# A change to a kernel

A Trainium2 kernel in raw Bass. Each change is traced through the code before it is run; then its result is given, and at the end why.

## The inputs

From the reference program:

~~~python
D_MODEL = 1024
BATCH = 1
SEQ = 512
DEPTH = 2
N_MIXERS = 2
MEM_LEN = 256
EPS = 1e-6
HG_HEADS = 8
HG_DIM = D_MODEL // HG_HEADS
HG_WIDTH = HG_HEADS * HG_DIM
HG_CHUNK = 64
GM_CHUNK = 128
GM_GROUPS = 8
GM_WIDTH = 2 * D_MODEL
GM_GROUP_DIM = GM_WIDTH // GM_GROUPS
XA_HEADS = 4
XA_DIM = D_MODEL // XA_HEADS
XA_WIDTH = XA_HEADS * XA_DIM
D_FF = 2816
N_HGRN = (DEPTH + 1) // 2
N_GMLP = DEPTH // 2
HG_IN = 4 * HG_WIDTH + XA_WIDTH
GM_IN = 2 * GM_WIDTH + XA_WIDTH
kernel_name = "hybrid_hgrn2_gmlp_memory_macaron"
_drawn_inputs = setup_inputs
def setup_inputs(seed: int = 0) -> dict:
    key = jax.random.key(seed)
    ks = iter(jax.random.split(key, 32))
    def nrm(shape, scale):
        return jax.random.normal(next(ks), shape, jnp.float32) * scale
    def gain(shape):
        return 1.0 + nrm(shape, 0.05)
    return {
        "x": nrm((BATCH, SEQ, D_MODEL), 1.0),
        "mem": nrm((BATCH, MEM_LEN, D_MODEL), 1.0),
        "mem_norm": gain((D_MODEL,)),
        "lb_logits": nrm((DEPTH + 1, HG_WIDTH), 0.1),
        "ffn1_norm": gain((DEPTH, D_MODEL)),
        "ffn1_w_in": nrm((DEPTH, D_MODEL, 2 * D_FF), D_MODEL ** -0.5),
        "ffn1_w_out": nrm((DEPTH, D_FF, D_MODEL), D_FF ** -0.5),
        "mix_norm": gain((DEPTH, D_MODEL)),
        "mem_w_kv": nrm((DEPTH, D_MODEL, 2 * XA_WIDTH), D_MODEL ** -0.5),
        "hgrn_w_in": nrm((N_HGRN, D_MODEL, HG_IN), D_MODEL ** -0.5),
        "hgrn_gnorm": gain((N_HGRN, HG_DIM)),
        "hgrn_w_out": nrm((N_HGRN, HG_WIDTH + XA_WIDTH, D_MODEL), (HG_WIDTH + XA_WIDTH) ** -0.5),
        "gmlp_w_in": nrm((N_GMLP, D_MODEL, GM_IN), D_MODEL ** -0.5),
        "gmlp_ln_g": gain((N_GMLP, GM_WIDTH)),
        "gmlp_ln_b": nrm((N_GMLP, GM_WIDTH), 0.02),
        "gmlp_w_s": nrm((N_GMLP, GM_GROUPS, GM_CHUNK, GM_CHUNK), GM_CHUNK ** -0.5),
        "gmlp_b_s": 1.0 + nrm((N_GMLP, GM_GROUPS, GM_CHUNK), 0.1),
        "gmlp_w_out": nrm((N_GMLP, GM_WIDTH + XA_WIDTH, D_MODEL), (GM_WIDTH + XA_WIDTH) ** -0.5),
        "ffn2_norm": gain((DEPTH, D_MODEL)),
        "ffn2_w_in": nrm((DEPTH, D_MODEL, 2 * D_FF), D_MODEL ** -0.5),
        "ffn2_w_out": nrm((DEPTH, D_FF, D_MODEL), D_FF ** -0.5),
        "final_norm": gain((D_MODEL,)),
    }
def setup_inputs(seed=0):
    import zlib
    import numpy as np
    out = dict(_drawn_inputs(seed))
    spreads = {}
    factors = {'mem_norm': 8.0,
     'lb_logits': 49.357,
     'gmlp_ln_g': 18.53,
     'gmlp_ln_b': 46.871,
     'hgrn_gnorm': 5.54,
     'gmlp_b_s': 6.622,
     'ffn2_norm': 6.035}
    for name, (base, spread) in spreads.items():
        noise = np.random.default_rng([zlib.crc32(name.encode()), seed]).standard_normal(out[name].shape)
        drawn = base * np.exp(spread * noise) if base else spread * noise
        out[name] = __import__('jax').numpy.asarray(drawn.astype(out[name].dtype))
    for name, factor in factors.items():
        out[name] = (out[name] * factor).astype(out[name].dtype)
    return out
~~~

## The kernel

This version passes the check below. Parts that the changes do not touch are left out, as marked.

~~~python
from contextlib import ExitStack
import numpy as np
import concourse.bass as bass
from concourse import mybir
from concourse.alu_op_type import AluOpType as ALU
F32 = mybir.dt.float32
F32R = mybir.dt.float32r
I32 = mybir.dt.int32
ACT = mybir.ActivationFunctionType
AX_X = mybir.AxisListType.X
P = 128
EPS = 1e-6
D = 1024
DB = D // P
T = 512
MEM = 256
MB = MEM // P
FF = 2816
FB = FF // P
HEADS = 8
CHUNK = 64
NCH = T // CHUNK
TB = T // P
GW = 2048
GB = GW // P
GROUPS = 8
XH = 4
# ... lines 28 to 38 stand in the diff
assert NROWS <= P
class Phase:
    quad = 0
    group = 0
    def __init__(self, units, groups):
        self.q0, self.g0 = Phase.quad, Phase.group
# ... lines 45 to 50 left out
def hybrid_trunk(nc, a, out):
# ... lines 52 to 54 left out
    for kind, units, groups in (("ffn_in", 44, 44), ("ffn_out", 24, 8), ("hgrn_in", 40, 40), ("hgrn_out", 16, 8),
                                ("ffn_in", 44, 44), ("ffn_out", 24, 8), ("ffn_in", 44, 44), ("ffn_out", 24, 8),
                                ("gmlp_in", 40, 40), ("gmlp_out", 24, 8), ("ffn_in", 44, 44), ("ffn_out", 24, 8)):
# ... lines 58 to 66 left out
    OUT_ROWS = {"ffn_out": [(0, 0, 8), (8, 8, 8), (16, 16, FB - 16)],
# ... lines 68 to 73 left out
    with ExitStack() as ctx:
        def sb(name, shape, dt=F32):
            return ctx.enter_context(nc.sbuf_tensor(name, shape, dt))
        sems = {}
        def sem(name):
            if name not in sems:
# ... lines 80 to 88 stand in the diff
        rstd = sb("rstd", [P, T])
        sq = sb("sq", [P, 2, T])
        tmp = sb("tmp", [P, 6, T])
        pair = sb("pair", [P, 2, T])
        bs_all = sb("bs_all", [P, GROUPS, P])
        q_row = sb("q_row", [P, P])
        small = sb("small", [P, 96])
        with nc.sbuf_tensor("h_hi", [P, DB, T], F32R) as h_hi, nc.sbuf_tensor("h_lo", [P, DB, T], F32R) as h_lo:
# ... lines 97 to 99 left out
        with nc.sbuf_tensor("act_hi", [P, 24, T], F32R) as act_hi, nc.sbuf_tensor("act_lo", [P, 24, T], F32R) as act_lo:
            pass
        work = sb("work", [P, 48, T])
        acc = [ctx.enter_context(nc.psum_tensor(f"acc{i}", [P, T], F32)) for i in range(LANES)]
        mix = [ctx.enter_context(nc.psum_tensor(f"mix{i}", [P, T], F32)) for i in range(4)]
        sq_sum, sq_one = sq[:, 0, :], sq[:, 1, :]
        mem_hi = act_hi[:, 0:4, :].rearrange("p b (k m) -> p (b k) m", k=2)
        mem_lo = act_lo[:, 0:4, :].rearrange("p b (k m) -> p (b k) m", k=2)
        mem_raw = work[:, 40:44, :].rearrange("p b t -> p (b t)").rearrange("p (mb c) -> p mb c", mb=MB)
        mem_g = work[:, 44:48, :].rearrange("p b (k m) -> p (b k) m", k=2)
        mem_junk = work[:, 36:38, :].rearrange("p b t -> p (b t)")
        x_raw = work[:, 16:24, :].rearrange("p b t -> p (b t)").rearrange("p (tb c) -> p tb c", tb=TB)
        vec_rows = work[:, 38, 0:P]
        def f32(ap):
            return ap.bitcast(F32)
        def loop(eng, lo, hi, body):
            if hi - lo == 1:
                body(lo)
            else:
                with eng.Fori(lo, hi) as it:
# ... lines 120 to 127 stand in the diff
        acc_read = sem("acc_read")
        xg_ready, h_hi_ready, h_lo_ready = sem("xg_ready"), sem("h_hi_ready"), sem("h_lo_ready")
        sq_ready, sq_sum_ready = sem("sq_ready"), sem("sq_sum_ready")
        ss_done, var_ready, std_ready, rstd_ready = (sem("ss_done"), sem("var_ready"), sem("std_ready"),
# ... lines 132 to 134 left out
        class Attention:
# ... lines 136 to 142 left out
            def load(self, pool):
                pool.wait_ge(unit_done, LANES * self.ph.q0)
# ... lines 145 to 242 left out
        class Hgrn:
# ... lines 244 to 254 left out
            def tensor(self, pe, h, j, finish):
# ... lines 256 to 276 left out
                if j == 1:
                    pe.wait_ge(sem("khat_t_ready"), n + 1)
                    pe.wait_ge(sem("v_t_ready"), n + 1)
                    for c in range(NCH - 1):
                        half, cols = slice(CHUNK * (c % 2), CHUNK * (c % 2 + 1)), pairs[c // 2]
                        bank = mix[3 * (c % 2)]
# ... lines 283 to 310 left out
                        dve.scalar_tensor_tensor(tmp[:, 5, :], mix[1][:], vecs[:, ROWS["hgrn_gnorm"]:ROWS["hgrn_gnorm"] + 1],
                                                 tmp[:, 5, :], ALU.mult, ALU.mult).then_inc(sem("o_scaled"), 1)
# ... lines 313 to 318 left out
                                          ALU.subtract).then_inc(sem("o_lo"), 1)
# ... lines 320 to 359 left out
                                           ALU.add).then_inc(sem("b_ready"), 1)
                    dve.wait_ge(sem("b_ready"), h + 1)
# ... lines 362 to 402 left out
                            act.wait_ge(sem("o_lo"), n)
                        act.activation(tmp[:, 4, :], mix[1][:], ACT.Square).then_inc(sem("o_squared"), 1)
                    if own:
                        act.wait_ge(sem("b_ready"), h + 1)
# ... lines 407 to 410 left out
            def pool(self, pool, h, j, own, mixer, finish):
# ... lines 412 to 426 left out
                if j == 1 and own:
# ... lines 428 to 431 left out
                    pool.tensor_tensor(self.q, tmp[:, 0, :], tmp[:, 1, :], ALU.mult).then_inc(sem("q_ready"), 1)
                if j == 2 and own:
                    pool.wait_ge(sem("f_exp"), h + 1)
                    stand_alone(pool)
                    pool.tensor_scalar(tmp[:, 3, :], tmp[:, 3, :], 1.0, None, ALU.add).then_inc(sem("f_den"), 1)
                    pool.wait_ge(sem("f_ready"), h + 1)
                    stand_alone(pool)
                    pool.tensor_scalar(self.k, tmp[:, 3, :], -1.0, 1.0, ALU.mult, ALU.add).then_inc(sem("k_ready"), 1)
                if j == 3 and own:
# ... lines 441 to 445 left out
                    pool.tensor_tensor(self.qdec, self.q, self.eb, ALU.mult).then_inc(sem("qdec_ready"), 1)
                    pool.wait_ge(sem("enb_ready"), h + 1)
                    pool.tensor_tensor(self.kinv, self.k, self.enb, ALU.mult).then_inc(sem("qdec_ready"), 1)
                    pool.wait_ge(sem("rest_exp"), h + 1)
                    pool.tensor_tensor(self.khat, self.k, tmp[:, 2, :], ALU.mult).then_inc(sem("khat_ready"), 1)
# ... lines 451 to 463 stand in the diff
                pool.affine_select(out=self.w_raw, in_=self.w_raw, compare_op=ALU.is_ge, fill=0.0, base=0,
                                   pattern=[[0, GROUPS], [-1, P]], channel_multiplier=1).then_inc(sem("ws_masked"), 1)
            def setup_tensor(self, pe, s):
# ... lines 467 to 567 left out
                dve.scalar_tensor_tensor(q_row[:], self.row_sums[:, g, :], vecs[:, bass.ds(ROWS["gmlp_ln_b"] + m, 1)],
                                         bs_all[:, g, :], ALU.mult, ALU.add).then_inc(sem("q_row_ready"), 1)
# ... lines 570 to 579 left out
            def mix_pool(self, pool, bt, j):
# ... lines 581 to 584 left out
                pool.tensor_tensor(t, t, work[:, 24 + m, :], ALU.mult).then_inc(sem("mix_prod"), 1)
            def mix_scalar(self, act, bt, j):
                m = LANES * bt + j
                act.wait_ge(sem("mix_prod"), m + 1)
                act.activation(act_hi[:, m, :], tmp[:, 4 + j % 2, :], ACT.Copy).then_inc(sem("mix_hi"), 1)
        v_stats_sb = sb("v_stats_sb", [P, TB, 4, 6])
        in_phases = [i for i, (kind, _) in enumerate(phases) if kind.endswith("_in")]
        mixes = {}
        for i, (kind, ph) in enumerate(phases):
            if kind == "hgrn_in":
                mixes[i] = (Attention(0, ph, 0, 24), Hgrn(ph))
            if kind == "gmlp_in":
                mixes[i] = (Attention(1, ph, 24, 32), Gmlp(ph))
# ... lines 598 to 607 stand in the diff
                return bass.ds(block * P, P)
            for layer in range(2):
                def kv_body(it, fresh=False):
                    for j in range(LANES):
                        load(4 * layer + it, j, kv_w[layer][:, :, cols(LANES * it + j)], fresh=fresh)
# ... lines 613 to 616 left out
            for kind, ph in phases:
# ... lines 618 to 640 left out
                else:
                    w = (ffn_w[n_ffn] if kind == "ffn_out" else hgrn_w if kind == "hgrn_out" else gmlp_w)[1]
                    rows = OUT_ROWS[kind]
# ... lines 644 to 649 left out
            out_v = out[0].rearrange("(tb p) c -> p tb c", p=P)
            for tb in range(TB):
                sp.wait_ge(sem("rows_by_vector" if tb % 2 == 0 else "rows_by_scalar"), tb // 2 + 1)
                sp.dma_start(out_v[:, tb, :], out_rows[:, tb, :]).then_inc(sem("stored"), 16)
            sp.wait_ge(sem("stored"), 16 * TB)
# ... lines 655 to 711 stand in the diff
            kv_turn(7, 3)
            h_parts = [(h_hi[:, k, :], h_lo[:, k, :]) for k in range(DB)]
            def in_unit(ph, s, it, j, first=False):
                def each(i):
                    pe.wait_ge(h_lo_ready, DB * s + i + 1)
                pe.wait_ge(acc_read, ph.g0 + LANES * it + j - 3)
                unit(ph.q0 + it, j, h_parts, acc[j][:], True, True, each if first and j == 0 else None)
                if first and j == 0:
                    if s == 0:
                        pe.wait_ge(sem("v_staged"), 32)
                    pe.wait_ge(sq_sum_ready, DB * (s + 1))
                    pe.matmul(mix[3][:], ones[:], sq_sum, start=True, stop=True).then_inc(ss_done, 1)
            s = n_ffn = 0
            for i, (kind, ph) in enumerate(phases):
# ... lines 726 to 765 left out
                else:
                    rows = OUT_ROWS[kind]
# ... lines 768 to 777 left out
                                        pe.wait_ge(sem("o_lo"), k + 1)
# ... lines 779 to 788 left out
                    def turn_out(it, g):
                        for gg in ([g - 1] if g else []) + ([g] if g == LANES - 1 else []):
                            m_ = LANES * it + gg
# ... lines 792 to 814 left out
            pe.wait_ge(sq_sum_ready, DB * (s + 1))
            pe.wait_ge(acc_read, Phase.group)
            for tb in range(TB):
                m = pe.matmul(acc[0][:, tb:tb + 1], sq_sum[:, tb * P:(tb + 1) * P], ones[:, 0:1], start=True, stop=True)
# ... lines 819 to 872 stand in the diff
            def h_rest(s, m_, t):
                dve.wait_ge(h_hi_ready, DB * s + m_ + 1)
                dve.tensor_tensor(h_lo[:, m_, :], t, f32(h_hi[:, m_, :]), ALU.subtract).then_inc(h_lo_ready, 1)
            def kv_body(it, first=False):
                def take(j):
                    dve.wait_ge(unit_done, LANES * it + j + 1)
# ... lines 879 to 896 stand in the diff
                dve.wait_ge(std_ready, s + 1)
                dve.reciprocal(rstd[:], rstd[:]).then_inc(rstd_ready, 1)
                dve.wait_ge(rstd_ready, s + 1)
            s = n_ffn = 0
            for i, (kind, ph) in enumerate(phases):
                if kind == "ffn_in":
# ... lines 903 to 906 left out
                    def body(it, first=False):
                        f0 = FB * n_ffn + 2 * it
                        def gate(j):
                            dve.wait_ge(unit_done, LANES * (ph.q0 + it) + j + 1)
                            dve.tensor_tensor(tmp[:, j, :], acc[j][:], rstd[:], ALU.mult).then_inc(acc_read, 1)
                        def up(j):
                            gate(j)
                            dve.wait_ge(acc_read, ph.g0 + LANES * it + j + 1)
                            dve.wait_ge(silu_done, f0 + j // 2 + 1)
                            dve.tensor_tensor(tmp[:, j, :], tmp[:, j, :], tmp[:, j - 1, :], ALU.mult).then_inc(prod_done, 1)
                        def rest(j):
                            f = 2 * it + j // 2
# ... lines 919 to 925 stand in the diff
                        gate(0)
                        lo(ph.q0 + it, 3)
                        up(1)
# ... lines 929 to 934 stand in the diff
                    loop(dve, 1, FB // 2, body)
# ... lines 936 to 985 stand in the diff
                    loop(dve, 2, 4, u_body)
                else:
                    rows = OUT_ROWS[kind]
                    nr = len(rows)
# ... lines 990 to 992 left out
                    def body(it, beside=None, last=False):
                        def take(g):
                            m_, t = LANES * it + g, tmp[:, 4 + g % 2, :]
                            dve.wait_ge(unit_done, LANES * (ph.q0 + nr * it + nr - 1) + g + 1)
                            dve.scalar_tensor_tensor(x[:, m_, :], acc[g][:], scale, x[:, m_, :], ALU.mult,
                                                     ALU.add).then_inc(acc_read, 1)
                            dve.wait_ge(acc_read, ph.g0 + m_ + 1)
                            if final and m_ >= 2:
                                dve.wait_ge(sem("out_turned"), m_ - 1)
                            gained(s, m_, t)
                            if not final:
# ... lines 1004 to 1015 stand in the diff
                        def beside(u):
                            if u < LANES:
                                hg.vector(dve, HEADS, u, False, True, True)
                            if u == LANES:
                                hg.vector(dve, HEADS + 1, 0, False, False, True)
# ... lines 1021 to 1040 left out
            dve.tensor_scalar(fin, acc[0][:, 0:TB], 1.0 / D, EPS, ALU.mult, ALU.add).then_inc(var_ready, 1)
            dve.wait_ge(std_ready, s + 1)
            dve.reciprocal(fin, fin).then_inc(rstd_ready, 1)
            dve.wait_ge(rstd_ready, s + 1)
            dve.wait_ge(sem("out_staged"), DB)
            for tb in (0, 2):
                dve.tensor_scalar(out_rows[:, tb, :], out_rows[:, tb, :], fin[:, tb:tb + 1], None,
# ... lines 1048 to 1071 stand in the diff
            def kv_body(it, first=False):
                def take(q, j, first):
# ... lines 1074 to 1095 stand in the diff
            s = n_ffn = 0
            for i, (kind, ph) in enumerate(phases):
                if kind == "ffn_in":
                    def body(it, first=False):
                        f0 = FB * n_ffn + 2 * it
                        def silu(j):
                            act.wait_ge(acc_read, ph.g0 + LANES * it + j + 1)
                            act.activation(tmp[:, j, :], tmp[:, j, :], ACT.Silu).then_inc(silu_done, 1)
# ... lines 1104 to 1110 stand in the diff
                        silu(0)
                        hi(ph.q0 + it, 3)
# ... lines 1113 to 1152 stand in the diff
                            if j == 1:
# ... lines 1154 to 1168 stand in the diff
                    loop(act, 2, 4, u_body)
                else:
                    nr = len(OUT_ROWS[kind])
                    s += 1
                    final = s == len(in_phases)
                    def body(it, beside=None, last=False):
                        def take(g):
                            m_, t = LANES * it + g, tmp[:, 4 + g % 2, :]
                            if not final:
                                h_top(s, m_, t)
                            else:
                                act.wait_ge(sem("out_turned"), m_ + 1)
                                act.activation(out_rows[:, :, m_ * P:(m_ + 1) * P],
                                               mix[g][:].rearrange("p (tb c) -> p tb c", tb=TB),
# ... lines 1183 to 1195 stand in the diff
                    if kind == "hgrn_out":
                        hg = mixes[i - 1][1]
                        def beside(u):
# ... lines 1199 to 1219 left out
            for tb in (1, 3):
                act.activation(out_rows[:, tb, :], out_rows[:, tb, :], ACT.Copy,
                               scale=fin[:, tb:tb + 1]).then_inc(sem("rows_by_scalar"), 1)
        @block.gpsimd
# ... lines 1224 to 1237 stand in the diff
            pool.memset(small[:, 40:41], EPS).then_inc(sem("consts"), 1)
            mask, restart = pair[:, 0, :].bitcast(I32), pair[:, 1, :]
            pool.memset(mask, 1).then_inc(sem("masks"), 1)
# ... lines 1241 to 1251 left out
            def squares(s, m_, source, count):
                pool.wait_ge(source, count)
                if not (type(m_) is int and m_ == 0 and s == 0):
                    pool.wait_ge(sq_sum_ready, DB * s + m_)
                pool.tensor_tensor(sq_one, x[:, m_, :], x[:, m_, :], ALU.mult).then_inc(sq_ready, 1)
                pool.wait_ge(sq_ready, DB * s + m_ + 1)
                pool.tensor_tensor(sq_sum, sq_sum, sq_one, ALU.add).then_inc(sq_sum_ready, 1)
            def store_k(q, j):
                pool.wait_ge(acc_read, LANES * q + j + 1)
                stand_alone(pool)
                pool.dma_start(k_scratch[LANES * q + j], tmp[:, j, 0:MEM]).then_inc(sem(f"k_stored{j}"), 16)
            def store_v(q, j):
# ... lines 1264 to 1274 stand in the diff
                    if j:
                        store_v(it, j - 1)
            kv_body(0, first=True)
            loop(pool, 1, 8, kv_body)
            store_v(7, 3)
            s = 0
            for i, (kind, ph) in enumerate(phases):
                if kind == "hgrn_in":
# ... lines 1283 to 1291 left out
                    loop(pool, 2, HEADS, body)
                    for j in range(LANES):
                        hg.pool(pool, HEADS, j, False, True, True)
                    hg.pool(pool, HEADS + 1, 0, False, False, True)
# ... lines 1296 to 1307 stand in the diff
                    if kind == "gmlp_out":
                        pool.wait_ge(sem("mix_lo"), GB)
                    pool.memset(sq_sum, 0.0).then_inc(sem("sq_zeroed"), 1)
                    pool.wait_ge(sem("sq_zeroed"), s)
                    def body(it):
                        for g in range(LANES):
                            m_ = LANES * it + g
# ... lines 1315 to 1331 left out
    for i, (shape, dtype) in enumerate(_OUTS):
# ... lines 1333 to 1337 left out
~~~

## The check

Each version is built for the chip and then run in the instruction-level simulator with its race detector on. The run must end, and the outputs must be finite and agree with the reference within bounds. A version can fail by a data race, a semaphore race, a deadlock, NaN or inf, wrong values, a read of memory that it has not written, or a refusal by the build. The simulator fills memory that was never written with NaN and refuses most reads of bytes that still belong to an earlier tile.

## Change 1, to the kernel above

~~~diff
--- before.py
+++ after.py
@@ -28,11 +28,11 @@
 XSCALE = 256 ** -0.5
 KU = 8
 LANES = 4
+VECTORS = (("mem_norm", DB), ("ffn1_norm", 2 * DB), ("mix_norm", 2 * DB), ("ffn2_norm", 2 * DB),
+           ("final_norm", DB), ("lb_logits", 3 * DB), ("hgrn_gnorm", 1), ("gmlp_ln_g", GB), ("gmlp_ln_b", GB))
 ROWS = {}
 _at = 0
-for _name, _n in (("mem_norm", DB), ("ffn1_norm", 2 * DB), ("mix_norm", 2 * DB), ("ffn2_norm", 2 * DB),
-                  ("final_norm", DB), ("lb_logits", 3 * DB), ("hgrn_gnorm", 1), ("gmlp_ln_g", GB),
-                  ("gmlp_ln_b", GB)):
+for _name, _n in VECTORS:
     ROWS[_name] = _at
     _at += _n
 NROWS = _at
@@ -80,9 +80,10 @@
                 sems[name] = ctx.enter_context(nc.semaphore(name))
             return sems[name]
         x = sb("x", [P, DB, T])
-        raw = sb("raw", [P, LANES, KU, P])
-        w_hi = sb("w_hi", [P, 2, KU, P], F32R)
-        w_lo = sb("w_lo", [P, 2, KU, P], F32R)
+        with nc.sbuf_tensor("raw", [P, LANES, KU, P], F32) as raw:
+            pass
+        w_lo = sb("w_lo", [P, LANES, KU, P], F32R)
+        w_hi = sb("w_hi", [P, LANES, KU, P], F32R)
         ident = sb("ident", [P, P])
         ones = sb("ones", [P, P])
         vecs = sb("vecs", [P, NROWS])
@@ -120,8 +121,11 @@
                     body(it)
         def stand_alone(eng):
             eng.sem_inc(sem("wait_passed"), 1)
-        def nxt(q, j):
-            return (q, j + 1) if j + 1 < LANES else (q + 1, 0)
+        def ahead(q, j):
+            return (q, j + 2) if j + 2 < LANES else (q + 1, j - 2)
+        def blocks_ahead(kind, r, g):
+            rows = OUT_ROWS[kind]
+            return rows[(r + (g >= 2)) % len(rows)][2]
         w_loaded = [sem(f"w_loaded{j}") for j in range(LANES)]
         w_hi_ready, w_lo_ready = sem("w_hi_ready"), sem("w_lo_ready")
         unit_done = sem("unit_done")
@@ -451,13 +455,14 @@
         class Gmlp:
             def __init__(self, phase):
                 self.ph = phase
-                self.w_raw = work[:, 14:16, :].rearrange("p b (k s) -> p (b k) s", s=P)
+                self.w_raw = pair[:].rearrange("p b (k s) -> p (b k) s", s=P)
                 self.w_turned = pair[:].rearrange("p b (k s) -> p (b k) s", s=P)
                 self.row_sums = sq[:].rearrange("p b (k s) -> p (b k) s", s=P)
                 self.mean_var = small[:, 48:56].rearrange("p (n z) -> p n z", z=2)
                 self.v_rstd = small[:, 56:60]
             def setup_pool(self, pool):
-                pool.wait_ge(unit_done, LANES * self.ph.q0)
+                pool.wait_ge(sem("o_lo"), HEADS)
+                pool.wait_ge(sem("b_ready"), HEADS)
                 pool.dma_start(self.w_raw, a["gmlp_w_s"][0].rearrange("g t s -> t g s")).then_inc(sem("ws_loaded"), 16)
                 pool.dma_start(bs_all[:], a["gmlp_b_s"][0:1].to_broadcast([P, GROUPS, P])).then_inc(sem("bs_loaded"), 16)
                 pool.wait_ge(sem("ws_loaded"), 16)
@@ -598,10 +603,11 @@
         block = ctx.enter_context(nc.Block())
         @block.sync
         def _(sp):
-            sp.dma_start(mem_raw, a["mem"][0].rearrange("(mb p) c -> p mb c", p=P)).then_inc(sem("mem_loaded"), 16)
+            for mb in range(MB):
+                sp.dma_start(mem_raw[:, mb, :], a["mem"][0, mb * P:(mb + 1) * P, :]).then_inc(sem(f"mem_loaded{mb}"), 16)
             def load(q, j, src, nkb=KU, fresh=False):
                 if not fresh:
-                    sp.wait_ge(w_lo_ready, LANES * q + j - 3)
+                    sp.wait_ge(unit_done, LANES * q + j - 3)
                     stand_alone(sp)
                 sp.dma_start(raw[:, j, 0:nkb, :], src).then_inc(w_loaded[j], 16)
             def cols(block):
@@ -655,57 +661,64 @@
         @block.tensor
         def _(pe):
             pe.wait_ge(sem("consts"), 4)
-            pe.wait_ge(sem("rows_loaded"), 16 * 9)
-            pe.transpose(mix[3][:, 0:NROWS], vec_rows[0:NROWS, :], ident[0:NROWS, 0:NROWS]).then_inc(sem("vecs_turned"), 1)
-            pe.wait_ge(sem("mem_normed"), MB)
-            for kb in range(DB):
-                if kb == 6:
-                    pe.wait_ge(sem("vecs_ready"), 1)
-                for mb in range(MB):
+            for mb in range(MB):
+                pe.wait_ge(sem(f"mem_loaded{mb}"), 16)
+                for kb in range(DB):
                     m = pe.transpose(mix[kb // 2][:, (kb % 2) * MEM + mb * P:(kb % 2) * MEM + (mb + 1) * P],
                                      mem_raw[:, mb, kb * P:(kb + 1) * P], ident[:])
-                if kb % 2:
-                    m.then_inc(sem("mem_turned"), 1)
-            pe.wait_ge(sem("x_loaded"), 16)
-            for m_ in range(DB):
-                if m_ == LANES:
-                    pe.wait_ge(sem("mem_gained"), DB)
-                bank = acc[m_] if m_ < LANES else mix[m_ - LANES]
+                    if mb == MB - 1 and kb % 2:
+                        m.then_inc(sem("mem_turned"), 1)
+            pe.wait_ge(sem("rows_loaded"), 16 * 9)
+            pe.transpose(acc[2][:, 0:NROWS], vec_rows[0:NROWS, :], ident[0:NROWS, 0:NROWS]).then_inc(sem("vecs_turned"), 1)
+            pe.wait_ge(sem("mem_rstd_wide"), MB)
+            for mb in range(MB):
+                m = pe.matmul(acc[3][:, mb * P:(mb + 1) * P], tmp[:, 5, mb * P:(mb + 1) * P], ident[:], start=True,
+                              stop=True)
+            m.then_inc(sem("mem_rstd_row"), 1)
+            def turn_x(u):
+                if u == 0:
+                    pe.wait_ge(sem("x_loaded"), 16)
+                if u >= 2:
+                    pe.wait_ge(sem("x_ready"), u - 1)
                 for tb in range(TB):
-                    m = pe.transpose(bank[:, tb * P:(tb + 1) * P], x_raw[:, tb, m_ * P:(m_ + 1) * P], ident[:])
+                    m = pe.transpose(mix[2 + u % 2][:, tb * P:(tb + 1) * P], x_raw[:, tb, u * P:(u + 1) * P], ident[:])
                 m.then_inc(sem("x_turned"), 1)
             def unit(q, j, operands, bank, start, stop, each=None):
                 pe.wait_ge(w_lo_ready, LANES * q + j + 1)
-                w = j % 2
                 last = len(operands) - 1
                 for i, (hi, lo) in enumerate(operands):
                     if each:
                         each(i)
-                    pe.matmul(bank, w_hi[:, w, i, :], hi, start=(start and i == 0), stop=False)
-                    pe.matmul(bank, w_hi[:, w, i, :], lo, start=False, stop=False)
-                    m = pe.matmul(bank, w_lo[:, w, i, :], hi, start=False, stop=(stop and i == last))
+                    pe.matmul(bank, w_hi[:, j, i, :], hi, start=(start and i == 0), stop=False)
+                    pe.matmul(bank, w_hi[:, j, i, :], lo, start=False, stop=False)
+                    m = pe.matmul(bank, w_lo[:, j, i, :], hi, start=False, stop=(stop and i == last))
                 m.then_inc(unit_done, 1)
             mem_parts = [(mem_hi[:, k, :], mem_lo[:, k, :]) for k in range(DB)]
             def kv_turn(q, j, first=False):
                 n = LANES * q + j
                 pe.wait_ge(acc_read, n + 1)
-                if not first:
-                    pe.wait_ge(sem("v_staged"), n - 3)
+                if not (first and j < 2):
+                    pe.wait_ge(sem("v_staged"), n - 1)
                 for mb in range(MB):
-                    m = pe.transpose(mix[j][:, mb * P:(mb + 1) * P], tmp[:, j, mb * P:(mb + 1) * P], ident[:])
+                    m = pe.transpose(mix[j % 2][:, mb * P:(mb + 1) * P], tmp[:, j, mb * P:(mb + 1) * P], ident[:])
                 m.then_inc(sem("kv_turned"), 1)
             def kv_body(it, first=False):
                 for j in range(LANES):
                     if first and j == 0:
                         pe.wait_ge(sem("mem_lo_ready"), 1)
-                        pe.wait_ge(sem("x_ready"), DB)
+                    if first and j == 2:
+                        pe.wait_ge(sem("vecs_ready"), 1)
+                    if first and j == 3:
+                        pe.wait_ge(sem("mem_rstd_ready"), 1)
                     if not first:
                         pe.wait_ge(acc_read, LANES * it + j - 3)
                     unit(it, j, mem_parts, acc[j][:, 0:MEM], True, True)
                     if j:
                         kv_turn(it, j - 1, first)
                     elif not first:
-                        kv_turn(it - 1, 3, False) if type(it) is not int or it > 1 else kv_turn(0, 3, True)
+                        kv_turn(it - 1, 3)
+                    if type(it) is int and it < 2:
+                        turn_x(LANES * it + j)
             kv_body(0, first=True)
             kv_body(1)
             loop(pe, 2, 8, kv_body)
@@ -819,54 +832,56 @@
             m.then_inc(ss_done, 1)
         @block.vector
         def _(dve):
-            def lo(q, j):
+            def lo(q, j, nkb=KU):
                 dve.wait_ge(w_hi_ready, LANES * q + j + 1)
-                dve.tensor_tensor(w_lo[:, j % 2], raw[:, j], f32(w_hi[:, j % 2]), ALU.subtract).then_inc(w_lo_ready, 1)
-            dve.wait_ge(sem("mem_squared"), MB)
-            mss = small[:, 60:62]
-            dve.tensor_scalar(mss, mss, 1.0 / D, EPS, ALU.mult, ALU.add).then_inc(sem("mem_var"), 1)
-            dve.wait_ge(sem("mem_std"), 1)
-            dve.reciprocal(mss, mss).then_inc(sem("mem_rstd"), 1)
-            dve.wait_ge(sem("mem_rstd"), 1)
-            for mb in range(MB):
-                dve.tensor_scalar(mem_raw[:, mb, :], mem_raw[:, mb, :], mss[:, mb:mb + 1], None,
-                                  ALU.mult).then_inc(sem("mem_normed"), 1)
+                dve.tensor_tensor(w_lo[:, j, 0:nkb], raw[:, j, 0:nkb], f32(w_hi[:, j, 0:nkb]), ALU.subtract).then_inc(w_lo_ready, 1)
             dve.wait_ge(sem("vecs_turned"), 1)
-            dve.tensor_copy(vecs[:], mix[3][:, 0:NROWS]).then_inc(sem("vecs_ready"), 1)
+            dve.tensor_copy(vecs[:], acc[2][:, 0:NROWS]).then_inc(sem("vecs_ready"), 1)
             dve.wait_ge(sem("vecs_ready"), 1)
             for kb in range(DB):
                 dve.wait_ge(sem("mem_turned"), kb // 2 + 1)
                 g = ROWS["mem_norm"] + kb
                 dve.tensor_scalar(mem_g[:, kb, :], mix[kb // 2][:, (kb % 2) * MEM:(kb % 2 + 1) * MEM], vecs[:, g:g + 1],
                                   None, ALU.mult).then_inc(sem("mem_gained"), 1)
-            for m_ in range(LANES):
-                dve.wait_ge(sem("x_turned"), m_ + 1)
-                dve.tensor_copy(x[:, m_, :], acc[m_][:]).then_inc(sem("x_ready"), 1)
+            lo(0, 0)
             dve.wait_ge(sem("mem_hi_ready"), 1)
             dve.tensor_tensor(mem_lo, mem_g, f32(mem_hi), ALU.subtract).then_inc(sem("mem_lo_ready"), 1)
-            lo(0, 0)
-            for m_ in range(LANES, DB):
-                dve.wait_ge(sem("x_turned"), m_ + 1)
-                dve.tensor_copy(x[:, m_, :], mix[m_ - LANES][:]).then_inc(sem("x_ready"), 1)
-            lg = [vecs[:, ROWS["lb_logits"] + DB * i:ROWS["lb_logits"] + DB * (i + 1)] for i in range(3)]
-            top, e = small[:, 64:72], [small[:, 72 + 8 * i:80 + 8 * i] for i in range(3)]
-            dve.tensor_tensor(top, lg[0], lg[1], ALU.max).then_inc(sem("lb_step"), 1)
-            dve.wait_ge(sem("lb_step"), 1)
-            dve.tensor_tensor(top, top, lg[2], ALU.max).then_inc(sem("lb_step"), 1)
-            dve.wait_ge(sem("lb_step"), 2)
-            for i in range(3):
-                dve.tensor_tensor(e[i], lg[i], top, ALU.subtract).then_inc(sem("lb_shifted"), 1)
-            dve.wait_ge(sem("lb_exp"), 1)
-            dve.tensor_tensor(top, e[0], e[1], ALU.add).then_inc(sem("lb_step"), 1)
-            dve.wait_ge(sem("lb_step"), 3)
-            dve.tensor_tensor(top, top, e[2], ALU.add).then_inc(sem("lb_step"), 1)
-            dve.wait_ge(sem("lb_step"), 4)
-            dve.reciprocal(top, top).then_inc(sem("lb_step"), 1)
-            dve.wait_ge(sem("lb_step"), 5)
-            dve.tensor_tensor(small[:, 24:32], e[0], top, ALU.mult).then_inc(sem("lb_step"), 1)
-            dve.wait_ge(sem("lb_step"), 6)
-            dve.tensor_scalar(small[:, 32:40], small[:, 24:32], -1.0, 1.0, ALU.mult, ALU.add).then_inc(sem("lb_step"), 1)
-            dve.wait_ge(sem("lb_step"), 7)
+            lo(0, 1)
+            mss = small[:, 60:62]
+            dve.wait_ge(sem("mem_squared"), MB)
+            dve.tensor_scalar(mss, mss, 1.0 / D, EPS, ALU.mult, ALU.add).then_inc(sem("mem_var"), 1)
+            dve.wait_ge(sem("mem_std"), 1)
+            dve.reciprocal(mss, mss).then_inc(sem("mem_rstd"), 1)
+            dve.wait_ge(sem("mem_rstd"), 1)
+            for mb in range(MB):
+                dve.tensor_scalar(tmp[:, 5, mb * P:(mb + 1) * P], ones[:], mss[:, mb:mb + 1], None,
+                                  ALU.mult).then_inc(sem("mem_rstd_wide"), 1)
+            dve.wait_ge(sem("mem_rstd_row"), 1)
+            dve.tensor_copy(rstd[:, 0:MEM], acc[3][:, 0:MEM]).then_inc(sem("mem_rstd_ready"), 1)
+            dve.wait_ge(sem("mem_rstd_ready"), 1)
+            def take_x(u):
+                dve.wait_ge(sem("x_turned"), u + 1)
+                dve.tensor_copy(x[:, u, :], mix[2 + u % 2][:]).then_inc(sem("x_ready"), 1)
+            def lower_bounds():
+                lg = [vecs[:, ROWS["lb_logits"] + DB * i:ROWS["lb_logits"] + DB * (i + 1)] for i in range(3)]
+                top, e = small[:, 64:72], [small[:, 72 + 8 * i:80 + 8 * i] for i in range(3)]
+                dve.tensor_tensor(top, lg[0], lg[1], ALU.max).then_inc(sem("lb_step"), 1)
+                dve.wait_ge(sem("lb_step"), 1)
+                dve.tensor_tensor(top, top, lg[2], ALU.max).then_inc(sem("lb_step"), 1)
+                dve.wait_ge(sem("lb_step"), 2)
+                for i in range(3):
+                    dve.tensor_tensor(e[i], lg[i], top, ALU.subtract).then_inc(sem("lb_shifted"), 1)
+                dve.wait_ge(sem("lb_exp"), 1)
+                dve.tensor_tensor(top, e[0], e[1], ALU.add).then_inc(sem("lb_step"), 1)
+                dve.wait_ge(sem("lb_step"), 3)
+                dve.tensor_tensor(top, top, e[2], ALU.add).then_inc(sem("lb_step"), 1)
+                dve.wait_ge(sem("lb_step"), 4)
+                dve.reciprocal(top, top).then_inc(sem("lb_step"), 1)
+                dve.wait_ge(sem("lb_step"), 5)
+                dve.tensor_tensor(small[:, 24:32], e[0], top, ALU.mult).then_inc(sem("lb_step"), 1)
+                dve.wait_ge(sem("lb_step"), 6)
+                dve.tensor_scalar(small[:, 32:40], small[:, 24:32], -1.0, 1.0, ALU.mult, ALU.add).then_inc(sem("lb_step"), 1)
+                dve.wait_ge(sem("lb_step"), 7)
             def gained(s, m_, t):
                 g = GAINS[s] + m_
                 dve.tensor_scalar(t, x[:, m_, :], vecs[:, bass.ds(g, 1)], None, ALU.mult).then_inc(xg_ready, 1)
@@ -879,18 +894,23 @@
                     if not first:
                         dve.wait_ge(sem(f"k_stored{j}"), 16 * it)
                         dve.wait_ge(sem("kv_turned"), LANES * it + j - 3)
-                    dve.tensor_copy(tmp[:, j, 0:MEM], acc[j][:, 0:MEM]).then_inc(acc_read, 1)
+                    dve.tensor_tensor(tmp[:, j, 0:MEM], acc[j][:, 0:MEM], rstd[:, 0:MEM], ALU.mult).then_inc(acc_read, 1)
+                    if type(it) is int and it < 2:
+                        take_x(LANES * it + j)
                 for j in range(LANES):
-                    lo(*nxt(it, j))
                     if j:
                         take(j - 1)
                     if j == 1:
+                        dve.wait_ge(sem("x_ready"), it + 1)
                         gained(0, it, tmp[:, 4, :])
                     if j == 2:
                         h_rest(0, it, tmp[:, 4, :])
+                    lo(*ahead(it, j))
                 take(3)
             kv_body(0, first=True)
-            loop(dve, 1, 8, kv_body)
+            kv_body(1)
+            lower_bounds()
+            loop(dve, 2, 8, kv_body)
             def norm_stats(s):
                 dve.wait_ge(ss_done, s + 1)
                 dve.tensor_scalar(rstd[:], mix[3][:], 1.0 / D, EPS, ALU.mult, ALU.add).then_inc(var_ready, 1)
@@ -919,7 +939,6 @@
                             dve.wait_ge(act_hi_ready, f0 + j // 2 + 1)
                             dve.tensor_tensor(act_lo[:, f, :], tmp[:, j, :], f32(act_hi[:, f, :]),
                                               ALU.subtract).then_inc(act_lo_ready, 1)
-                        lo(ph.q0 + it, 1)
                         lo(ph.q0 + it, 2)
                         if first:
                             norm_stats(s)
@@ -929,6 +948,7 @@
                         lo(ph.q0 + it + 1, 0)
                         rest(1)
                         gate(2)
+                        lo(ph.q0 + it + 1, 1)
                         up(3)
                         rest(3)
                     body(0, first=True)
@@ -936,50 +956,50 @@
                 elif kind == "hgrn_in":
                     att, hg = mixes[i]
                     for u in range(12):
-                        lo(*nxt(ph.q0 + u // LANES, u % LANES))
                         if u == 1:
                             norm_stats(s)
                         att.vector(dve, u)
                         if u >= 8:
                             hg.vector(dve, 0, u - 8, True, False, False)
+                        lo(*ahead(ph.q0 + u // LANES, u % LANES))
                     def body(h, finish=True):
                         for j in range(LANES):
-                            lo(*nxt(ph.q0 + 2 + h, j))
                             hg.vector(dve, h, j, True, True, finish)
+                            lo(*ahead(ph.q0 + 2 + h, j))
                     body(1, finish=False)
                     loop(dve, 2, HEADS, body)
                 elif kind == "gmlp_in":
                     att, gm = mixes[i]
                     for u in range(12):
-                        lo(*nxt(ph.q0 + u // LANES, u % LANES))
                         if u == 1:
                             norm_stats(s)
                         gm.setup_vector(dve, u)
                         att.vector(dve, u)
                         if u >= 8:
                             gm.v_vector(dve, 0, u - 8, first=True)
+                        lo(*ahead(ph.q0 + u // LANES, u % LANES))
                     def v_body(it):
                         for j in range(LANES):
-                            lo(*nxt(ph.q0 + 2 + it, j))
                             gm.v_vector(dve, it, j)
                             gm.v_stats(dve, it, j)
+                            lo(*ahead(ph.q0 + 2 + it, j))
                     loop(dve, 1, 4, v_body)
                     for j in range(LANES):
-                        lo(*nxt(ph.q0 + 6, j))
                         if j == 0:
                             gm.v_vector(dve, 4, 0)
                         else:
                             gm.u_vector(dve, 0, j - 1)
                         gm.v_stats(dve, 4, j)
+                        lo(*ahead(ph.q0 + 6, j))
                     gm.v_stats_end(dve)
                     gm.u_vector(dve, 0, 3)
                     def u_body(it):
                         for j in range(LANES):
-                            lo(*nxt(ph.q0 + 6 + it, j))
                             gm.norm_vector(dve, it - 1, j)
                             if j:
                                 gm.u_vector(dve, it, j - 1)
                                 gm.mix_vector(dve, it - 1, j - 1)
+                            lo(*ahead(ph.q0 + 6 + it, j))
                         gm.u_vector(dve, it, 3)
                         gm.mix_vector(dve, it - 1, 3)
                     u_body(1)
@@ -1004,12 +1024,12 @@
                                 h_rest(s, m_, t)
                         for r in range(nr):
                             for g in range(LANES):
-                                if not (last and r == nr - 1 and g == LANES - 1):
-                                    lo(*nxt(ph.q0 + nr * it + r, g))
                                 if beside:
                                     beside(LANES * r + g)
                                 if r == nr - 1 and g:
                                     take(g - 1)
+                                if not (last and r == nr - 1 and g >= 2):
+                                    lo(*ahead(ph.q0 + nr * it + r, g), blocks_ahead(kind, r, g))
                         take(3)
                     if kind == "hgrn_out":
                         hg = mixes[i - 1][1]
@@ -1048,24 +1068,27 @@
                                   ALU.mult).then_inc(sem("rows_by_vector"), 1)
         @block.scalar
         def _(act):
+            at = 0
+            for name, n in VECTORS:
+                v = a[name]
+                flat = v if len(v.shape) == 1 else v.rearrange("l c -> (l c)")
+                act.dma_start(vec_rows[at:at + n, :], flat.rearrange("(r c) -> r c", c=P)).then_inc(sem("rows_loaded"), 16)
+                at += n
             act.dma_start(x_raw, a["x"][0].rearrange("(tb p) c -> p tb c", p=P)).then_inc(sem("x_loaded"), 16)
-            def hi(q, j, fresh=False, q_int=None):
+            def hi(q, j, nkb=KU):
                 act.wait_ge(w_loaded[j], 16 * (q + 1))
-                if not fresh:
-                    act.wait_ge(unit_done, LANES * q + j - 1)
-                act.activation(w_hi[:, j % 2], raw[:, j], ACT.Copy).then_inc(w_hi_ready, 1)
-            act.wait_ge(sem("mem_loaded"), 16)
+                act.activation(w_hi[:, j, 0:nkb], raw[:, j, 0:nkb], ACT.Copy).then_inc(w_hi_ready, 1)
             for mb in range(MB):
+                act.wait_ge(sem(f"mem_loaded{mb}"), 16)
                 act.activation(mem_junk, mem_raw[:, mb, :], ACT.Square,
                                accum_out=small[:, 60 + mb:61 + mb]).then_inc(sem("mem_squared"), 1)
                 act.wait_ge(sem("mem_squared"), mb + 1)
+            hi(0, 0)
+            act.wait_ge(sem("mem_gained"), DB)
+            act.activation(mem_hi, mem_g, ACT.Copy).then_inc(sem("mem_hi_ready"), 1)
+            hi(0, 1)
             act.wait_ge(sem("mem_var"), 1)
             act.activation(small[:, 60:62], small[:, 60:62], ACT.Sqrt).then_inc(sem("mem_std"), 1)
-            hi(0, 0, fresh=True)
-            act.wait_ge(sem("mem_gained"), DB)
-            act.activation(mem_hi, mem_g, ACT.Copy).then_inc(sem("mem_hi_ready"), 1)
-            act.wait_ge(sem("lb_shifted"), 3)
-            act.activation(small[:, 72:96], small[:, 72:96], ACT.Exp).then_inc(sem("lb_exp"), 1)
             def h_top(s, m_, t):
                 act.wait_ge(xg_ready, DB * s + m_ + 1)
                 act.activation(h_hi[:, m_, :], t, ACT.Copy).then_inc(h_hi_ready, 1)
@@ -1074,22 +1097,24 @@
                     act.wait_ge(sem("kv_turned"), LANES * q + j + 1)
                     if not first:
                         act.wait_ge(sem(f"kv_stored{j}"), 16 * q)
-                    act.activation(tmp[:, j, MEM:2 * MEM], mix[j][:, 0:MEM], ACT.Copy).then_inc(sem("v_staged"), 1)
+                    act.activation(tmp[:, j, MEM:2 * MEM], mix[j % 2][:, 0:MEM], ACT.Copy).then_inc(sem("v_staged"), 1)
                 for j in range(LANES):
-                    hi(*nxt(it, j), fresh=(first and j == 0))
                     if j == 1:
                         h_top(0, it, tmp[:, 4, :])
                         if not first:
                             take(it - 1, 3, type(it) is int and it == 1)
                     if j >= 2:
                         take(it, j - 2, first)
+                    hi(*ahead(it, j))
                 take(it, 2, first)
             kv_body(0, first=True)
             kv_body(1)
+            act.wait_ge(sem("lb_shifted"), 3)
+            act.activation(small[:, 72:96], small[:, 72:96], ACT.Exp).then_inc(sem("lb_exp"), 1)
             loop(act, 2, 8, kv_body)
             act.wait_ge(sem("kv_turned"), 32)
             act.wait_ge(sem("kv_stored3"), 16 * 7)
-            act.activation(tmp[:, 3, MEM:2 * MEM], mix[3][:, 0:MEM], ACT.Copy).then_inc(sem("v_staged"), 1)
+            act.activation(tmp[:, 3, MEM:2 * MEM], mix[1][:, 0:MEM], ACT.Copy).then_inc(sem("v_staged"), 1)
             def root(s):
                 act.wait_ge(var_ready, s + 1)
                 act.activation(rstd[:], rstd[:], ACT.Sqrt).then_inc(std_ready, 1)
@@ -1104,7 +1129,6 @@
                         def top(j):
                             act.wait_ge(prod_done, f0 + j // 2 + 1)
                             act.activation(act_hi[:, 2 * it + j // 2, :], tmp[:, j, :], ACT.Copy).then_inc(act_hi_ready, 1)
-                        hi(ph.q0 + it, 1)
                         hi(ph.q0 + it, 2)
                         if first:
                             root(s)
@@ -1113,40 +1137,40 @@
                         top(1)
                         hi(ph.q0 + it + 1, 0)
                         silu(2)
+                        hi(ph.q0 + it + 1, 1)
                         top(3)
                     body(0, first=True)
                     loop(act, 1, FB // 2, body)
                 elif kind == "hgrn_in":
                     att, hg = mixes[i]
                     for u in range(12):
-                        hi(*nxt(ph.q0 + u // LANES, u % LANES))
                         if u == 1:
                             root(s)
                         att.scalar(act, u)
                         if u >= 8:
                             hg.scalar(act, 0, u - 8, True, False, False)
+                        hi(*ahead(ph.q0 + u // LANES, u % LANES))
                     def body(h, finish=True):
                         for j in range(LANES):
-                            hi(*nxt(ph.q0 + 2 + h, j))
                             hg.scalar(act, h, j, True, True, finish)
+                            hi(*ahead(ph.q0 + 2 + h, j))
                     body(1, finish=False)
                     loop(act, 2, HEADS, body)
                 elif kind == "gmlp_in":
                     att, gm = mixes[i]
                     for u in range(12):
-                        hi(*nxt(ph.q0 + u // LANES, u % LANES))
                         if u == 1:
                             root(s)
                         att.scalar(act, u)
                         if u >= 8:
                             gm.v_scalar(act, 0, u - 8, first=True)
+                        hi(*ahead(ph.q0 + u // LANES, u % LANES))
                     def v_body(it):
                         for j in range(LANES):
-                            hi(*nxt(ph.q0 + 2 + it, j))
                             gm.v_scalar(act, it, j)
+                            hi(*ahead(ph.q0 + 2 + it, j))
                     loop(act, 1, 4, v_body)
                     for j in range(LANES):
-                        hi(*nxt(ph.q0 + 6, j))
                         if j == 0:
                             gm.v_scalar(act, 4, 0)
                         else:
@@ -1154,15 +1178,16 @@
                                 act.wait_ge(sem("v_blk_turned"), GB)
                                 act.activation(work[:, GB - 1, :], mix[1][:], ACT.Copy).then_inc(sem("v_stored"), 1)
                             gm.u_scalar(act, 0, j - 1)
+                        hi(*ahead(ph.q0 + 6, j))
                     act.wait_ge(sem("v_var"), 1)
                     act.activation(gm.v_rstd, gm.v_rstd, ACT.Sqrt).then_inc(sem("v_std"), 1)
                     gm.u_scalar(act, 0, 3)
                     def u_body(it):
                         for j in range(LANES):
-                            hi(*nxt(ph.q0 + 6 + it, j))
                             if j:
                                 gm.u_scalar(act, it, j - 1)
                                 gm.mix_scalar(act, it - 1, j - 1)
+                            hi(*ahead(ph.q0 + 6 + it, j))
                         gm.u_scalar(act, it, 3)
                         gm.mix_scalar(act, it - 1, 3)
                     u_body(1)
@@ -1183,13 +1208,13 @@
                                                ACT.Copy).then_inc(sem("out_staged"), 1)
                         for r in range(nr):
                             for g in range(LANES):
-                                if not (last and r == nr - 1 and g == LANES - 1):
-                                    hi(*nxt(ph.q0 + nr * it + r, g))
                                 if beside:
                                     beside(LANES * r + g)
                                 late = 2 if final else 1
                                 if r == nr - 1 and g >= late:
                                     take(g - late)
+                                if not (last and r == nr - 1 and g >= 2):
+                                    hi(*ahead(ph.q0 + nr * it + r, g), blocks_ahead(kind, r, g))
                         if final:
                             take(2)
                         take(3)
@@ -1224,14 +1249,6 @@
         def _(pool):
             pool.memset(ident[:], 0.0).then_inc(sem("consts"), 1)
             pool.memset(ones[:], 1.0).then_inc(sem("consts"), 1)
-            at = 0
-            for name, n in (("mem_norm", DB), ("ffn1_norm", 2 * DB), ("mix_norm", 2 * DB), ("ffn2_norm", 2 * DB),
-                            ("final_norm", DB), ("lb_logits", 3 * DB), ("hgrn_gnorm", 1), ("gmlp_ln_g", GB),
-                            ("gmlp_ln_b", GB)):
-                v = a[name]
-                flat = v if len(v.shape) == 1 else v.rearrange("l c -> (l c)")
-                pool.dma_start(vec_rows[at:at + n, :], flat.rearrange("(r c) -> r c", c=P)).then_inc(sem("rows_loaded"), 16)
-                at += n
             pool.wait_ge(sem("consts"), 2)
             pool.affine_select(out=ident[:], in_=ident[:], compare_op=ALU.not_equal, fill=1.0, base=0,
                                pattern=[[-1, P]], channel_multiplier=1).then_inc(sem("consts"), 1)
@@ -1264,11 +1281,11 @@
                 pool.wait_ge(sem("v_staged"), LANES * q + j + 1)
                 stand_alone(pool)
                 pool.dma_start(v_scratch[LANES * q + j], tmp[:, j, MEM:2 * MEM]).then_inc(sem(f"kv_stored{j}"), 16)
-            pool.wait_ge(sem("x_ready"), DB)
             def kv_body(it, first=False):
                 for j in range(LANES):
+                    if j == 3:
+                        squares(0, it, sem("x_ready"), it + 1)
                     if j == 0:
-                        squares(0, it, sem("x_ready"), DB)
                         if not first:
                             store_v(it - 1, 3)
                     store_k(it, j)
@@ -1296,12 +1313,13 @@
                 elif kind == "gmlp_in":
                     att, gm = mixes[i]
                     att.load(pool)
-                    gm.setup_pool(pool)
                     def body(bt):
                         for j in range(LANES):
                             gm.mix_pool(pool, bt, j)
                     loop(pool, 0, 4, body)
                 elif not kind.endswith("_in"):
+                    if kind == "hgrn_out":
+                        mixes[in_phases[4]][1].setup_pool(pool)
                     s += 1
                     pool.wait_ge(ss_done, s)
                     pool.wait_ge(sem("sq_zeroed"), s - 1) if s > 1 else None
~~~

### Trace

1. Hunks in order.
   - `VECTORS` names the nine-entry list.
   - `raw` is freed at once, so `w_lo` takes its bytes. `w_lo` and `w_hi` get 4 lanes.
   - `ahead` replaces `nxt`; `blocks_ahead` is new.
   - Gmlp `w_raw` moves from `work` to `pair`. `setup_pool` waits on `o_lo` and `b_ready`.
   - SP loads mem in two DMAs. `load` waits on `unit_done`.
   - PE turns raw mem into `mix[0..3]`, vectors into `acc[2]`, and a rstd row into `acc[3]`. x goes through `mix[2..3]` and kv through `mix[0..1]`.
   - DVE scales kv by `rstd`, takes x in trips 0 and 1, and runs `lower_bounds` after trip 1. `lo` moves two units ahead.
   - ACT issues the vector DMAs, drops the `unit_done` wait in `hi`, and moves the Exp.
   - Pool drops the vector DMAs and the `x_ready` wait, moves `squares`, and calls `setup_pool` in `hgrn_out`.

2. Space. Before: raw 16 KiB, w_hi 8, w_lo 8, giving 32 per partition. After: 16 shared by raw and w_lo, plus w_hi 16, again 32. There is no growth.

3. Does the alias lose weights? `lo(q,j)` computes `w_lo[:, j] = raw[:, j] - w_hi[:, j]` over identical positions, so the overlap is exact and elementwise, on one lane. The next DMA into lane j waits for `unit_done >= 4q+j-3`. For q=1, j=0 that is 1, unit (0,0); for q=5, j=2 it is 19, unit (4,2), whose increment rides the last matmul reading `w_lo`. The same chain through `w_loaded[j] >= 16*(q+1)` covers the wait removed from `hi`: w_hi[j] is rewritten only after unit (q-1,j). `w_loaded[j]` never has two loads in flight. Closed.

4. Are `hi` and `lo` counts still in unit order? The prologue does (0,0) and (0,1). kv trip it then does (it,2), (it,3), (it+1,0), (it+1,1). `ffn_in` does (q,2), (q,3), (q+1,0), (q+1,1) on both engines. Elsewhere the end of step u-1 does u+1, as `nxt` at the start of u did. In `ffn_out` with rows 8, 8, 6: r=1, g=2 goes to row 2 and takes 6 blocks; r=2, g=1 stays at 6; r=2, g=2 wraps to row 0 and takes 8. The next phase's lanes 0 and 1 are full. The last trip skips g 2 and 3, which have no successor. Closed.

5. Prologue. PE turns mem with mb outer; `mem_turned` counts 1..4 on mb=1, odd kb, when bank kb//2 is complete, and DVE waits `kb // 2 + 1`. PE is then on later banks, so no shared bank. Nine vector DMAs give 144, matching `16 * 9`; `vec_rows` is work 38, beside `mem_junk` 36:38 and `mem_raw` 40:44. `ones` read by DVE is ordered through `vecs_turned`, after PE's `consts` 4.

6. Is the deferred norm correct? `tmp[:, 5]` holds rstd[k] in every column; times the identity, output [m,n] = rstd[n] on all partitions. `rstd[:, 0:MEM]` scales the kv columns, which are memory tokens, and the weight product is linear. The second `start=True` matmul clears bits and not data, as the Trainium skill's PSUM page states, and the two halves are disjoint. The values stay right. DVE reads one PSUM and one SBUF operand, which is legal. `norm_stats(0)` rewrites rstd after `ss_done`, behind PE's `acc_read` 32. Closed.

7. Prologue cycle? ACT: hi(0,0), waits `mem_gained`, mem_hi, hi(0,1), waits `mem_var`. DVE: gains, lo(0,0), mem_lo, lo(0,1), var, waits std, wide. PE waits `mem_rstd_wide` before any unit, and nothing leading there needs a unit. No cycle.

8. PSUM in kv. Unit (0,2) into `acc[2]` waits `vecs_ready`; unit (0,3) into `acc[3]` waits `mem_rstd_ready`. kv_turn n waits `v_staged >= n-1`, meaning n-2 is staged, the last user of the same `mix[j % 2]`: n=2 waits 1, n=3 waits 2, n=30 waits 29. The final staging reads `mix[1]`, lane 3. `turn_x(0)` into `mix[2]` follows unit (0,0), behind `mem_lo_ready` and so all gains. turn_x(2) waits `x_ready` 1 and turn_x(7) waits 6, both the previous occupant. Collisions are ordered.

9. Can kv lock? Trip 0 on DVE: lo(0,2), take(0) with take_x(0), x_ready 1, gained, lo(0,3). PE: unit 0, turn_x 0, unit 1, kv_turn 0, turn_x 1, unit 2. ACT at j=1 waits xg_ready 1, already coming. In the middle, it=4: ACT take(3,3) waits kv_turned 16, which PE gives after unit (4,0); then hi(4,3) follows. Unit (4,2) already has its weights from j=0. unit (5,0) needs hi(5,0), after take(4,0), after unit (4,1). Last trip: x_ready 8 is the true total, and `squares` at it=7 asks 8. Progress holds.

10. `lower_bounds` on DVE after trip 1 waits for `lb_exp`. ACT reaches the Exp after take(1,2), whose turn needs acc_read 7, already given. No cycle. Users of its result follow in `hgrn_in`.

11. x_raw stays until turn_x(7). It is work 16:24; mem_hi is work 0:4 and mem_lo 24:28 through the alias. The first FFN writes of act_hi come behind x_ready and unit counts. Closed.

12. Does `w_raw` overwrite masks in use? `pair` holds `mask` and `restart`. Their reads stand in omitted lines. `b_ready` 8 marks the scan of the last head and `o_lo` 8 its finished output, after the masked scores. `in_phases[4]` is 8, gmlp_in. Can Pool's wait for `o_lo` 8 block its producer? DVE emits it in hgrn_out at `beside` up to u=4, before the first take at u=5, and Pool's hgrn work came earlier. It does not. The affine_select waits `ws_loaded`.

13. `w_raw` and `w_turned` are now the same bytes. Group g is turned through PSUM and, if written back to group g after its transpose, replaces only consumed data. Lines 467 to 567 are left out, so the granularity cannot be confirmed; nothing printed contradicts it.

14. Removing Pool's `x_ready` wait: `squares` carries its own, it+1, and the stores carry theirs. Closed.

15. No printed line gives a failure. The riskiest new access is the load into bytes shared by `raw` and `w_lo`, closed by `sp.wait_ge(unit_done, LANES * q + j - 3)`; the in-place turn in `pair` keeps some doubt. The forecast is a pass.

Verdict before the run: it passes the check (chance of passing: 81 in 100).

### Result

The version passed the check.

## Why change 1 passed

A near version read memory that it had not written, or went out of bounds:

~~~text
RuntimeError: Attempt to read data for sbuf tensor raw (id: 7) accessed memory that's potentially conflicting with
  - w_lo (line 76, 
~~~

From that version to this one:

~~~diff
--- before.py
+++ after.py
@@ -124,4 +124,7 @@
         def ahead(q, j):
             return (q, j + 2) if j + 2 < LANES else (q + 1, j - 2)
+        def blocks_ahead(kind, r, g):
+            rows = OUT_ROWS[kind]
+            return rows[(r + (g >= 2)) % len(rows)][2]
         w_loaded = [sem(f"w_loaded{j}") for j in range(LANES)]
         w_hi_ready, w_lo_ready = sem("w_hi_ready"), sem("w_lo_ready")
@@ -830,7 +833,7 @@
         @block.vector
         def _(dve):
-            def lo(q, j):
+            def lo(q, j, nkb=KU):
                 dve.wait_ge(w_hi_ready, LANES * q + j + 1)
-                dve.tensor_tensor(w_lo[:, j], raw[:, j], f32(w_hi[:, j]), ALU.subtract).then_inc(w_lo_ready, 1)
+                dve.tensor_tensor(w_lo[:, j, 0:nkb], raw[:, j, 0:nkb], f32(w_hi[:, j, 0:nkb]), ALU.subtract).then_inc(w_lo_ready, 1)
             dve.wait_ge(sem("vecs_turned"), 1)
             dve.tensor_copy(vecs[:], acc[2][:, 0:NROWS]).then_inc(sem("vecs_ready"), 1)
@@ -1027,5 +1030,5 @@
                                     take(g - 1)
                                 if not (last and r == nr - 1 and g >= 2):
-                                    lo(*ahead(ph.q0 + nr * it + r, g))
+                                    lo(*ahead(ph.q0 + nr * it + r, g), blocks_ahead(kind, r, g))
                         take(3)
                     if kind == "hgrn_out":
@@ -1073,7 +1076,7 @@
                 at += n
             act.dma_start(x_raw, a["x"][0].rearrange("(tb p) c -> p tb c", p=P)).then_inc(sem("x_loaded"), 16)
-            def hi(q, j):
+            def hi(q, j, nkb=KU):
                 act.wait_ge(w_loaded[j], 16 * (q + 1))
-                act.activation(w_hi[:, j], raw[:, j], ACT.Copy).then_inc(w_hi_ready, 1)
+                act.activation(w_hi[:, j, 0:nkb], raw[:, j, 0:nkb], ACT.Copy).then_inc(w_hi_ready, 1)
             for mb in range(MB):
                 act.wait_ge(sem(f"mem_loaded{mb}"), 16)
@@ -1212,5 +1215,5 @@
                                     take(g - late)
                                 if not (last and r == nr - 1 and g >= 2):
-                                    hi(*ahead(ph.q0 + nr * it + r, g))
+                                    hi(*ahead(ph.q0 + nr * it + r, g), blocks_ahead(kind, r, g))
                         if final:
                             take(2)
~~~

The easy place to break is the shared home of `raw` and `w_lo`. `raw` is freed at once and `w_lo` takes its bytes, so after `lo` a lane holds `w_lo` data until a new load covers it. The third row of `ffn_out` is `(16, 16, FB - 16)`, six blocks, and `load` writes only `raw[:, j, 0:nkb, :]`. Blocks 6 and 7 of that lane then still belong to `w_lo`.

The near version read all eight: `act.activation(w_hi[:, j], raw[:, j], ACT.Copy)` and the matching subtraction. Its message says a read of `raw` met bytes of `w_lo`. The message is cut before it names the instruction; likely it is the ACT copy, since `hi` comes before `lo` in every lane.

This version passes `blocks_ahead(kind, r, g)`, so both engines touch only the loaded blocks: r=1, g=2 gives 6, r=2, g=1 gives 6, r=2, g=2 gives 8. The old kernel could read all eight because `raw` had its own memory, full from earlier loads. The rule is the checker's, from the stated check and the message. That the `ffn_out` loads pass `nkb` 6 stands in left-out lines. Reuse of a lane in time is held by `sp.wait_ge(unit_done, LANES * q + j - 3)`.

On a chip. No chip run of this version is shown, and a pass in the simulator leaves that open.

The trace in hindsight. The forecast was right. Step 3 settled the overlap in time and step 4 ran `blocks_ahead` with the right values, 6, 6 and 8. Neither asked what a read of eight blocks would meet after a six-block load, so step 15 named the lane reload as the riskiest access and missed the one that the near version failed on. Step 12 rested on left-out mask readers and `o_lo` issue, and step 13 on the left-out turn of `w_raw` in `pair`; the pass settles both for the simulator only.

To carry over. When a staging buffer is laid over the buffer computed from it, compare the extent of every read with the extent of the latest load, above all for the shorter last row; ordering the reuse alone does not cover the blocks that the load leaves out.
